# A change to a kernel

A Trainium2 kernel in raw Bass. Each change is traced through the code before it is run; then its result is given, and at the end why.

## The inputs

From the reference program:

~~~python
D_MODEL = 1024
BATCH = 1
SEQ = 512
DEPTH = 1
HEAD_DIM = 64
GROUP_WIDTH = D_MODEL // 4
MIX_WIDTH = 4 * GROUP_WIDTH
N_GROUP_HEADS = GROUP_WIDTH // HEAD_DIM
SHORT_CONV_K = 3
DSWA_CONFIGS = ((128, 1), (512, 4), (2048, 16))
POOL_WINDOWS = (2, 4, 8, 16)
POOL_GROUP = GROUP_WIDTH // len(POOL_WINDOWS)
ROPE_THETA = 500000.0
ROPE_DIM = HEAD_DIM // 4
Q_BLOCK = 128
MEM_LEN = 256
XA_HEADS = 4
XA_HEAD_DIM = D_MODEL // XA_HEADS
D_FF = ((8 * D_MODEL // 3 + 127) // 128) * 128
FFN_CONV_K = 3
RMS_EPS = 1e-6
NEG_INF = -1e30
FORGET_BIAS_INIT = 3.0
N_IN = 3 * GROUP_WIDTH + 3 * GROUP_WIDTH + 3 * GROUP_WIDTH + N_GROUP_HEADS + GROUP_WIDTH
DEPTH_2 = 2
N_A = DEPTH_2 // 2
N_B = DEPTH_2 - N_A
CHUNK = 128
D_GATE = D_MODEL
N_GROUPS = 8
GROUP_DIM = D_GATE // N_GROUPS
N_HEADS = 8
V_DIM = 2 * HEAD_DIM
QK_WIDTH = N_HEADS * 2 * HEAD_DIM
V_WIDTH = N_HEADS * V_DIM
D_FF_2 = int(math.ceil(8 * D_MODEL / 3 / 256) * 256)
EPS = 1e-6
_drawn_inputs = setup_inputs
def setup_inputs(seed=0):
    out = dict(first_inputs(seed))
    for name, value in second_inputs(seed + 1).items():
        if name != "x":
            out[name + "_2"] = value
    return out
def setup_inputs(seed=0):
    import zlib
    import numpy as np
    out = dict(_drawn_inputs(seed))
    spreads = {}
    factors = {'b_forget': 64.0,
     'pool_scale': 5.366,
     'g_xa': 8.0,
     'g_mem': 8.0,
     'g_ffn': 3.279,
     'b_norm_2': 3.349,
     'b_lambda_2': 5.808,
     'b_subln_2': 3.457}
    for name, (base, spread) in spreads.items():
        noise = np.random.default_rng([zlib.crc32(name.encode()), seed]).standard_normal(out[name].shape)
        drawn = base * np.exp(spread * noise) if base else spread * noise
        out[name] = __import__('jax').numpy.asarray(drawn.astype(out[name].dtype))
    for name, factor in factors.items():
        out[name] = (out[name] * factor).astype(out[name].dtype)
    return out
~~~

## The kernel

This version passes the check below. Parts that the changes do not touch are left out, as marked.

~~~python
import math
from contextlib import ExitStack
import numpy as np
import concourse.bass as bass
from concourse import mybir
F32 = mybir.dt.float32
F32R = mybir.dt.float32r
I32 = mybir.dt.int32
ALU = mybir.AluOpType
ACT = mybir.ActivationFunctionType
AX = mybir.AxisListType
P = 128
D = 1024
S = 512
KC = D // P
M = 256
MB = M // P
TB = S // P
HD = 64
FF = 2816
FC = FF // P
G = D // 4
GC = G // P
N_FORGET = G // HD
XA_HEADS = 4
XC = D // XA_HEADS // P
# ... lines 27 to 29 left out
MASKED = 1e30
# ... lines 31 to 38 left out
XQ_FIRST = 3
MEM_LAG = 4
DIFF_SLOTS = 4
BAND = S + S - P
# ... lines 43 to 61 left out
CAT = {}
N_CONSTS = 0
for _name, _n in CONSTS:
    CAT[_name] = N_CONSTS
    N_CONSTS += _n
TWO_PI = 2.0 * math.pi
TURN_1 = 201.0 / 32.0
TURN_2 = round((TWO_PI - TURN_1) * 2.0 ** 17) / 2.0 ** 17
TURN_3 = round((TWO_PI - TURN_1 - TURN_2) * 2.0 ** 27) / 2.0 ** 27
TURN_4 = TWO_PI - TURN_1 - TURN_2 - TURN_3
ROUNDER = 1.5 * 2.0 ** 23
PI_BELOW = 3.1415925
def bass_two_blocks(nc, weights, x_cols, mem_cols, positions, params, consts, dil_table, head_rows, alibi_table, head_picks,
# ... lines 75 to 78 left out
    def stage(name, *signals):
        return {s: sem(f"{name}_{s}") for s in signals}
    def at(const, i=None, per=0):
        return const if i is None else const + i * per
# ... lines 83 to 94 left out
    with ctx:
        def sb(name, shape, dt=F32, where=ctx):
            return where.enter_context(nc.sbuf_tensor(name, shape, dt))
# ... lines 98 to 100 left out
        w_raw = sb("w_raw", [P, 2, D])
# ... lines 102 to 104 left out
        con = sb("con", [P, N_CONSTS])
# ... lines 106 to 115 left out
        s_ctx = ExitStack()
        mix = dict(hi=sb("mix_hi", [P, KC, S], F32R, s_ctx), lo=sb("mix_lo", [P, KC, S], F32R, s_ctx))
        kv_ctx = ExitStack()
        xa = dict(hi=mix["hi"], lo=mix["lo"], k=sb("xa_k", [P, KC, M], F32, kv_ctx), v=sb("xa_v", [P, MB, D], F32, kv_ctx))
        kv_ctx.close()
        rope = dict(
            pos=sb("pos", [P, S], I32, s_ctx), ang=sb("ang", [P, S], F32, s_ctx),
            turns=sb("turns", [P, S], F32, s_ctx), red=sb("red", [P, S], F32, s_ctx),
            cos=sb("cos", [P, S], F32, s_ctx), sin=sb("sin", [P, S], F32, s_ctx),
            prod=sb("rope_prod", [P, S], F32, s_ctx), g1=sb("gate_a", [P, S], F32, s_ctx))
        m_ctx = ExitStack()
        mix.update(
            proj=sb("proj", [P, 17, S], F32, m_ctx), v=sb("mix_v", [P, TB, 2 * G], F32, m_ctx),
            dil=sb("dil", [P, BAND], F32, m_ctx),
            c_rows=sb("c_rows", [P, S], F32, m_ctx), nci=sb("nci", [P, TB, N_FORGET], F32, m_ctx))
        memory = dict(
            sq=sb("mem_sq", [P, 2, M], F32, m_ctx), acc=sb("mem_acc", [P, M], F32, m_ctx),
            rms=sb("mem_rms", [P, M], F32, m_ctx), rms_rows=sb("mem_rms_rows", [P, MB], F32, m_ctx),
            r_cols=sb("mem_r_cols", [P, M], F32, m_ctx), r_rows=sb("mem_r_rows", [P, MB], F32, m_ctx))
        m_top = ExitStack()
        rope.update(
            heads=sb("heads", [P, N_FORGET * P], F32, m_top),
            g2=sb("gate_b", [P, S], F32, m_top),
            g3=sb("gate_c", [P, S], F32, m_top), g4=sb("gate_d", [P, S], F32, m_top),
            pad=sb("pad", [P, S + 16], F32, m_top), win=sb("win", [P, S + 16], F32, m_top),
            win2=sb("win2", [P, S + 16], F32, m_top), z=sb("pooled", [P, GC, S], F32, m_top),
            pool_w=sb("pool_w", [P, GC, P], F32, m_top))
        m_top.close()
        def attention_buffers(tag, where, q_cols, k_cols, v_cols, n_e, s_cols, turned):
            names = {}
            for set_ in range(2):
                for part, cols in (("q", q_cols), ("k", k_cols), ("v", v_cols)):
                    for half in ("hi", "lo"):
                        names[f"{part}{half}{set_}"] = sb(f"{tag}_{part}_{half}{set_}", [P, cols], F32R, where)
            names["pt_hi"] = sb(f"{tag}_pt_hi", [P, 2, turned], F32R, where)
            names["pt_lo"] = sb(f"{tag}_pt_lo", [P, 2, turned], F32R, where)
            names["e"] = sb(f"{tag}_e", [P, n_e, s_cols], F32, where)
            names["least"] = sb(f"{tag}_least", [P, n_e], F32, where)
            names["sums"] = sb(f"{tag}_sums", [P, n_e], F32, where)
            names["inv"] = sb(f"{tag}_inv", [P, n_e], F32, where)
            return names
        at1 = dict(e=sb("at1_e", [P, 3, S], F32, m_ctx), least=sb("at1_least", [P, 3], F32, m_ctx),
                   sums=sb("at1_sums", [P, 3], F32, m_ctx), inv=sb("at1_inv", [P, 3], F32, m_ctx),
                   pt_hi=xg_hi[:, 4:6, :], pt_lo=xg_lo[:, 4:6, :])
# ... lines 160 to 165 left out
        def mem_split(to, c):
            return to[:, c // 2, c % 2 * M:(c % 2 + 1) * M]
        def mem_input(c):
            if c < 4:
                return squares[:, c // 2, c % 2 * M:(c % 2 + 1) * M]
# ... lines 171 to 177 stand in the diff
        ffn = dict(
            hi=sb("hid_hi", [P, FC, S], F32R, f_ctx), lo=sb("hid_lo", [P, FC, S], F32R, f_ctx),
            ua=sb("up_a", [P, S + 2], F32, f_ctx), ug=sb("up_g", [P, S + 2], F32, f_ctx),
            ta=sb("conv_a", [P, S], F32, f_ctx), tg=sb("conv_g", [P, S], F32, f_ctx),
            gate=sb("gate", [P, S], F32, f_ctx), h=sb("hid", [P, S], F32, f_ctx))
# ... lines 183 to 198 left out
        da = dict(
            v=sb("da_v", [P, TB, D], F32, d_ctx), o=sb("da_o", [P, KC, S], F32, d_ctx),
            xb_hi=sb("xb_hi", [P, KC, S], F32R, d_ctx), xb_lo=sb("xb_lo", [P, KC, S], F32R, d_ctx),
            alibi=sb("alibi", [P, BAND], F32, d_ctx), bias=sb("da_bias", [P, 2, BAND], F32, d_ctx),
# ... lines 203 to 211 left out
        ps = ctx.enter_context(nc.psum_tensor("ps", [P, 8, S], F32))
        ident = con[:, CAT["ident"]:CAT["ident"] + P]
        ones = con[:, CAT["ones"]:CAT["ones"] + P]
# ... lines 215 to 221 stand in the diff
        w_ready = sem("weights_ready")
        used = sem("units_used")
        x_ready = sem("x_ready")
# ... lines 225 to 230 left out
        r_ready = sem("r_ready")
        rows_sums_ready = sem("row_square_sums_ready")
        rows_rms_ready = sem("row_rms_ready")
        rows_ready = sem("r_rows_ready")
        w_in = stage("w_in", "evacuated", "v_ready")
        gate = stage("gate", "steps", "abs", "exp", "c", "turned", "rows")
        rot = stage("rope", "steps", "trig", "swapped", "prod", "prod_cos", "done")
        small = stage("mixer", "steps", "conv", "pooled", "product", "hi")
        mix_ready = sem("mix_ready")
        a1 = stage("at1", "staged_hi", "staged", "v_staged", "scores", "least", "exps", "inv", "probs", "turned", "pt_hi", "pt",
                   "pv", "out_hi", "bias", "bias_steps")
        a2 = stage("at2", "staged_hi", "staged", "v_staged", "scores", "least", "exps", "inv", "probs", "turned", "pt_hi", "pt",
# ... lines 243 to 247 left out
        mem = stage("mem", "hi", "lo", "sq", "summed", "sums", "rms", "r", "k_ready", "v_ready")
        xqs = stage("xq", "ready")
# ... lines 250 to 257 left out
        finals = stage("final", "scaled", "stored")
        NORM = {"mix": 0, "xa": 1, "ffn": 2, "first": 3, "a": 4, "ffn0": 5, "kv": 6, "ffn1": 7, "final": 8}
        SPLIT = {"mix": 0, "xa": 1, "ffn": 2, "first": 3, "ffn0": 4, "kv": 5, "ffn1": 6}
        ROWS = {"mix": 0, "first": 1, "a": 2, "kv": 3}
# ... lines 262 to 271 stand in the diff
                    sp.dma_start(w_raw[:, s, :], weights[bass.ds(i * 2 + s, 1), :, :].rearrange("u p n -> p (u n)")
                                 ).then_inc(w_loaded[s], 16)
            for u in range(N_UNITS // 2 * 2, N_UNITS):
                sp.wait_ge(w_ready, u - 1)
                sp.dma_start(w_raw[:, u % 2, :], weights[u]).then_inc(w_loaded[u % 2], 16)
# ... lines 277 to 281 left out
        def _(pe):
            def product(to, wh, wl, xh, xl, start, stop):
                nc.tensor.matmul(to, wh, xh, start=start, stop=False)
                nc.tensor.matmul(to, wh, xl, start=False, stop=False)
                return nc.tensor.matmul(to, wl, xh, start=False, stop=stop)
            def tile(s, k):
                return w_hi[:, s, k * P:(k + 1) * P], w_lo[:, s, k * P:(k + 1) * P]
            def panel(u, i, to, hi, lo, chunks_ready=None):
                pe.wait_ge(w_ready, at(u + 1, i, 2))
                for k in range(KC):
# ... lines 292 to 294 left out
                    mm = product(to, wh, wl, hi[:, k, :], lo[:, k, :], k == 0, k == KC - 1)
# ... lines 296 to 316 left out
            def into_residual(name, n, bank0, hi, lo, ready, chunk_ready, bank_free):
                u0 = FIRST[name]
                def unit(k, i, first, final):
# ... lines 320 to 323 left out
                    for j in range(KC):
# ... lines 325 to 327 left out
                        mm = product(ps[:, (bank0 + j) % 8, :], wh, wl, hi[:, kk, :], lo[:, kk, :], first, final)
# ... lines 329 to 353 left out
            with pe.Fori(0, 7) as i:
                for s in range(2):
                    pe.wait_ge(w_in["evacuated"], at(s + 1, i, 2))
# ... lines 357 to 392 stand in the diff
                b, h = t % 8 // 2, t % 2
                rows = slice(HD * h, HD * h + HD)
# ... lines 395 to 402 left out
            def turn(t):
# ... lines 404 to 406 left out
                for j in range(t % 8 // 2 + 1):
                    mm = nc.tensor.transpose(ps[:, 2 + t % 2, j * P:(j + 1) * P], at1["e"][:, t % 3, j * P:(j + 1) * P], ident)
                mm.then_inc(a1["turned"], 1)
            def weigh(t):
                b, h = t % 8 // 2, t % 2
                pe.wait_ge(a1["pt"], t + 1)
                if t % 8 == 0:
                    pe.wait_ge(a1["v_staged"], t // 8 + 1)
                    pe.wait_ge(mix_ready, 4 + t // 8)
                vh, vl = group_buffers(t, ("vhi", "vlo"))
                for j in range(b + 1):
                    cols = slice(j * P, (j + 1) * P)
                    mm = product(ps[:, 4 + h, b * P:(b + 1) * P], vh[:, cols], vl[:, cols],
                                 at1["pt_hi"][:, t % 2, cols], at1["pt_lo"][:, t % 2, cols], j == 0, j == b)
                mm.then_inc(a1["pv"], 1)
            def memory_half(t):
                m, half = t // 2, t % 2
                u = FIRST["mem_k"] + m
                if half == 0:
# ... lines 426 to 431 stand in the diff
                        pe.wait_ge(mem["k_ready"], m - 1)
                    if m == KC:
                        pe.wait_ge(mem["k_ready"], KC)
                    if m == KC + 4:
                        pe.wait_ge(mem["v_ready"], MB)
                if m < KC:
                    for k in range(KC // 2 * half, KC // 2 * (half + 1)):
                        wh, wl = tile(u % 2, k)
                        mm = product(ps[:, 6 + m % 2, 0:M], wh, wl, mem_split(xg_hi, k), mem_split(xg_lo, k), k == 0, k == KC - 1)
                else:
                    k = 2 * (m % 4) + half
                    cols = slice(half * S, (half + 1) * S)
                    for b in range(MB):
                        block_ = slice(b * P, (b + 1) * P)
                        mm = product(ps[:, 6 + b, :], mem_split(xg_hi, k)[:, block_], mem_split(xg_lo, k)[:, block_],
# ... lines 447 to 449 left out
                if t == 1:
                    pe.wait_ge(mem["summed"], KC)
                    nc.tensor.matmul(ps[:, 7, 0:M], ones, memory["acc"][:], start=True, stop=True)
                    for b in range(MB):
                        mm = nc.tensor.matmul(ps[:, 7, M + b:M + b + 1], memory["acc"][:, b * P:(b + 1) * P], ones[:, 0:1],
                                              start=True, stop=True)
                    mm.then_inc(mem["sums"], 1)
            for t in range(MIX_ITEMS + 5):
                if 0 <= t - 3 < MIX_ITEMS:
# ... lines 459 to 464 stand in the diff
                    weigh(t - 5)
            into_residual("w_out", KC, 0, mix["hi"], mix["lo"], mix_ready, lambda k: k + 1,
                          {0: (a1["least"], MIX_ITEMS), 2: (a1["pt"], MIX_ITEMS), 4: (mix_ready, 8),
                           6: (mem["v_ready"], 2 * MB)})
# ... lines 469 to 475 left out
            def scores(t):
# ... lines 477 to 482 left out
                for d in range(XC):
                    qc = slice(d * S + b * P, d * S + (b + 1) * P)
                    kc = slice(d * M, (d + 1) * M)
                    mm = product(ps[:, t % 2, 0:M], qh[:, qc], ql[:, qc], kh[:, kc], kl[:, kc], d == 0, d == XC - 1)
                mm.then_inc(a2["scores"], 1)
            def turn(t):
                pe.wait_ge(a2["probs"], t + 1)
                if t >= 2:
                    pe.wait_ge(a2["pt"], t - 1)
# ... lines 492 to 511 stand in the diff
                u = u0 + XQ_FIRST + j
                if t % 2 == 0:
# ... lines 514 to 516 left out
                    if j >= 2:
                        pe.wait_ge(xqs["ready"], XQ_FIRST + j - 1)
                for k in range(KC // 2 * (t % 2), KC // 2 * (t % 2 + 1)):
                    wh, wl = tile(u % 2, k)
# ... lines 521 to 536 stand in the diff
            st = ffn_stages["up"]
            hidden("up", "ffn", st, 0)
            into_residual("down", FC, 2, ffn["hi"], ffn["lo"], st["hid"], lambda k: k + 1,
                          {0: (r_ready, NORM["ffn"] + 1), 6: (st["scaled"], 2 * FC - 1), 7: (st["scaled"], 2 * FC)})
# ... lines 541 to 640 left out
                def weigh(n):
                    s, b = n // TB, n % TB
                    pe.wait_ge(a3["pt"], at(base + n + 1, c, 8))
                    if b == 0:
                        pe.wait_ge(a3["v_staged"], at(base // TB + s + 1, c, 2))
                        pe.wait_ge(a3["out"], at(base // TB + s + 1, c, 2))
                    vh, vl = at3[f"vhi{s % 2}"], at3[f"vlo{s % 2}"]
                    for j in range(b + 1):
                        cols = slice(j * P, (j + 1) * P)
                        mm = product(ps[:, 6, b * P:(b + 1) * P], vh[:, cols], vl[:, cols],
                                     at3["pt_hi"][:, n % 2, cols], at3["pt_lo"][:, n % 2, cols], j == 0, j == b)
                    mm.then_inc(a3["pv"], 1)
# ... lines 653 to 693 left out
        def _(act):
            def split(u, i=None):
                if u >= N_UNITS:
                    return
                act.wait_ge(w_loaded[u % 2], at(16 * (u // 2 + 1), i, 16))
                if u >= 2:
                    act.wait_ge(used, at(u - 1, i, 2))
                nc.scalar.activation(w_hi[:, u % 2, :], w_raw[:, u % 2, :], ACT.Copy).then_inc(w_hi_ready, 1)
            def norm_input(norm, gain, finals_only=False):
# ... lines 703 to 709 stand in the diff
                        nc.scalar.activation(xg_hi[:, c, :], x[:, c, :], ACT.Copy, scale=column(gain, c)).then_inc(xg_hi_ready, 1)
                    k = KC * n + c
# ... lines 712 to 738 left out
                    split(u0 + n + 1)
            def into_residual(name, n, norm, gain):
# ... lines 741 to 751 stand in the diff
            u0 = FIRST["w_in"]
            split(u0 + 2)
            act.wait_ge(lams["dots"], 4)
            nc.scalar.activation(lam_exp[:], lam_dot[:], ACT.Exp).then_inc(lams["exps"], 1)
            with act.Fori(0, 4) as i:
                split(u0 + 3, i)
                split(u0 + 4, i)
            act.wait_ge(w_in["evacuated"], 1)
            nc.scalar.activation(rope["g1"][0:N_FORGET, :], mix["proj"][0:N_FORGET, 0, :], ACT.Abs,
# ... lines 761 to 767 stand in the diff
                act.wait_ge(small["conv"], c + 1)
                nc.scalar.activation(mix["hi"][:, c, :], mix["proj"][:, 1 + c, :], ACT.Copy).then_inc(small["hi"], 1)
            for c in range(GC):
                act.wait_ge(small["product"], c + 1)
                nc.scalar.activation(mix["hi"][:, GC + c, :], ps[:, c, :], ACT.Copy, scale=column("pool_scale", c)).then_inc(small["hi"], 1)
            split(u0 + 21)
            split(u0 + 22)
# ... lines 775 to 784 stand in the diff
            act.dma_start(squares[:].rearrange("p a t -> p (a t)"), mem_cols[:, 0:4, :].rearrange("p c t -> p (c t)")
                          ).then_inc(loads["mem"], 16)
            act.dma_start(square_sum[:], mem_cols[:, 4:6, :].rearrange("p c t -> p (c t)")).then_inc(loads["mem"], 16)
            act.dma_start(mix["proj"][:, 0, :], mem_cols[:, 6:8, :].rearrange("p c t -> p (c t)")).then_inc(loads["mem"], 16)
            act.wait_ge(rot["done"], 4)
            act.wait_ge(w_in["evacuated"], 17)
            act.wait_ge(w_in["v_ready"], TB)
            act.wait_ge(used, FIRST["w_in"] + 2 * KC + 5)
            def stage_part(g, name, src, scale):
                to = at1[f"{name}{g % 2}"].rearrange("p (a n) -> p a n", a=src.shape[1])
# ... lines 795 to 848 left out
            for t in range(MIX_ITEMS + 6):
# ... lines 850 to 855 left out
                g = t // 8 + 1
                if t % 8 == 1 and g < 2 * GC:
# ... lines 858 to 863 stand in the diff
                memory_out(t - MEM_LAG)
            u0 = FIRST["w_out"]
# ... lines 866 to 870 left out
            if last_phase < 1:
                return
# ... lines 873 to 880 stand in the diff
            def stage_qk(g):
                if g >= 2:
                    act.wait_ge(a2["scores"], TB * (g - 1))
                stage_part(g, "khi", xa["k"][:, XC * g:XC * (g + 1), :], 1.0)
                act.wait_ge(xqs["ready"], XC * (g + 1))
# ... lines 886 to 892 stand in the diff
                if t >= 3:
                    act.wait_ge(a2["turned"], t - 2)
                act.wait_ge(a2["least"], t + 1)
# ... lines 896 to 912 stand in the diff
                if t % TB == 1 and t > 2 * TB:
                    output(t // TB - 2)
# ... lines 915 to 1111 left out
        def _(dve):
            def split(u, i=None):
                if u >= N_UNITS:
                    return
                dve.wait_ge(w_hi_ready, at(u + 1, i, 2))
                nc.vector.tensor_tensor(w_lo[:, u % 2, :], w_raw[:, u % 2, :], w_hi[:, u % 2, :].bitcast(F32),
                                        ALU.subtract).then_inc(w_ready, 1)
# ... lines 1119 to 1131 left out
            def scaled(to, bank, signal, cols=S, r=None):
                return nc.vector.tensor_tensor(to, ps[:, bank, 0:cols], r_cols[:] if r is None else r,
                                               ALU.mult).then_inc(signal, 1)
            def chunk(t, c):
                return t[:, bass.ds(c, 1), :].rearrange("p a n -> p (a n)")
# ... lines 1137 to 1144 left out
            def into_residual(name, n, norm, gain, bank0, final_splits=True):
# ... lines 1146 to 1148 left out
                for j in range(KC + 1):
                    if j < KC:
                        if j < KC - 1:
                            dve.wait_ge(proj_sums, (KC - 1) * RESIDUALS.index(name) + j + 1)
                        else:
                            dve.wait_ge(used, FIRST[name] + n)
                        nc.vector.tensor_tensor(x[:, j, :], ps[:, (bank0 + j) % 8, :], x[:, j, :],
                                                ALU.add).then_inc(x_ready, 1)
# ... lines 1157 to 1184 stand in the diff
            for h in range(2):
                a, b = (lam_in[:, (2 * h + k) * HD:(2 * h + k + 1) * HD] for k in range(2))
                nc.vector.tensor_tensor_reduce(a, a, b, 1.0, 0.0, ALU.mult, ALU.add, lam_dot[:, h:h + 1]).then_inc(lams["dots"], 1)
            nc.vector.tensor_tensor(par[:, AT["a_gain"]:AT["a_gain"] + KC], par[:, AT["g_first"]:AT["g_first"] + KC],
                                    par[:, AT["a_norm"]:AT["a_norm"] + KC], ALU.mult).then_inc(lams["dots"], 1)
            nc.vector.tensor_scalar(subln[:], column("b_subln"), 1.0 - LAMBDA_INIT, None, ALU.mult).then_inc(lams["dots"], 1)
            norm_r("mix", True)
            u0 = FIRST["w_in"]
# ... lines 1193 to 1203 stand in the diff
            counted[0] = 0
            g1, g2, g3, g4 = (t[0:N_FORGET, :] for t in (rope["g1"], rope["g2"], rope["g3"], rope["g4"]))
            def gate_steps(p):
                if p == 0:
                    step(nc.vector.tensor_scalar(g3, g2, 2.0, None, ALU.add), gate["steps"])
                    step(nc.vector.reciprocal(g1, g3), gate["steps"])
                if p == 1:
                    step(nc.vector.tensor_tensor(g3, g2, g1, ALU.mult), gate["steps"])
                    step(nc.vector.tensor_tensor(g4, g3, g3, ALU.mult), gate["steps"])
                if p == 2:
                    step(nc.vector.tensor_scalar(g1, g4, 1.0 / 15, None, ALU.mult), gate["steps"])
# ... lines 1215 to 1221 left out
                    step(nc.vector.tensor_scalar(g2, mix["proj"][0:N_FORGET, 0, :], column("b_forget", 0, slice(0, N_FORGET)),
                                                 0.0, ALU.add, ALU.min), gate["steps"])
# ... lines 1224 to 1227 left out
                if p == 7:
                    nc.vector.tensor_tensor_scan(mix["c_rows"][0:N_FORGET, :], g3, g2, 0.0, ALU.mult, ALU.add).then_inc(gate["c"], 1)
            dve.wait_ge(gate["exp"], 1)
            for p in range(8):
                dve.wait_ge(used, u0 + 10 + p)
# ... lines 1233 to 1243 stand in the diff
                    dve.wait_ge(rot["done"], c)
                nc.vector.tensor_tensor(rope["prod"][:], ps[:, 2 + c % 2, :], rope["sin"][:], ALU.mult).then_inc(rot["prod"], 1)
                nc.vector.tensor_tensor(pc, pc, rope["cos"][:], ALU.mult).then_inc(rot["prod_cos"], 1)
                dve.wait_ge(rot["prod_cos"], c + 1)
                dve.wait_ge(rot["prod"], c + 1)
                nc.vector.tensor_tensor(pc, pc, rope["prod"][:], ALU.add).then_inc(rot["done"], 1)
# ... lines 1250 to 1305 left out
                nc.vector.tensor_tensor(at1["pt_lo"][:, t % 2, 0:w], ps[:, 2 + t % 2, 0:w],
                                        at1["pt_hi"][:, t % 2, 0:w].bitcast(F32), ALU.subtract).then_inc(a1["pt"], 1)
# ... lines 1308 to 1356 left out
                return
            norm_r("xa")
            u0 = FIRST["xq"]
# ... lines 1360 to 1366 stand in the diff
                dve.wait_ge(a2["staged_hi"], n_split)
                hi, lo = (at2[f"{name}{half}{g % 2}"][:].rearrange("p (a n) -> p a n", a=src.shape[1]) for half in ("hi", "lo"))
                if scale is None:
                    return nc.vector.tensor_tensor(lo, src, hi.bitcast(F32), ALU.subtract)
                return nc.vector.scalar_tensor_tensor(out=lo, in0=src, scalar=scale, in1=hi.bitcast(F32), op0=ALU.mult,
# ... lines 1372 to 1380 left out
            def probs(t):
                k = t % 3
                dve.wait_ge(a2["exps"], t + 1)
                nc.vector.reciprocal(at2["inv"][:, k:k + 1], at2["sums"][:, k:k + 1]).then_inc(a2["inv"], 1)
                dve.wait_ge(a2["inv"], t + 1)
# ... lines 1386 to 1394 stand in the diff
                    nc.vector.tensor_tensor(xa["lo"][:, XC * h + d, :], ps[:, 4 + d, :], xa["hi"][:, XC * h + d, :].bitcast(F32),
# ... lines 1396 to 1401 stand in the diff
                    query_panel(XQ_FIRST + t // 2 - 1, 6 + (t // 2 - 1) % 2)
                if t % TB == 1 and t > 2 * TB:
# ... lines 1404 to 1624 left out
                    nc.vector.tensor_tensor(at3["pt_lo"][:, n % 2, 0:w], ps[:, 4 + n % 2, 0:w],
                                            at3["pt_hi"][:, n % 2, 0:w].bitcast(F32), ALU.subtract).then_inc(a3["pt"], 1)
# ... lines 1627 to 1663 left out
        def _(pool):
            def sum_squares(norm, sums=square_sum):
                n = NORM[norm]
                for c in range(KC):
                    k = KC * n + c
                    pool.wait_ge(sq_ready, k + 1)
                    if c == 0:
                        nc.gpsimd.tensor_copy(sums[:], squares[:, 0, :]).then_inc(summed, 1)
# ... lines 1672 to 1677 stand in the diff
            pool.dma_start(rope["heads"][:], head_rows).then_inc(loads["tables"], 16)
            pool.dma_start(mix["dil"][:], dil_table).then_inc(loads["tables"], 16)
            sum_squares("mix")
            counted = [0]
            def step(ins):
                counted[0] += 1
                ins.then_inc(small["steps"], 1)
                pool.wait_ge(small["steps"], counted[0])
# ... lines 1686 to 1697 left out
                nc.gpsimd.tensor_tensor(mix["proj"][:, 1 + c, :], b_, rope["win"][:, 0:S], ALU.mult).then_inc(small["steps"], 1)
# ... lines 1699 to 1703 left out
                step(nc.gpsimd.tensor_copy(u[:, 16:], mix["proj"][:, 7 + c, :]))
# ... lines 1705 to 1717 left out
                pool.sem_inc(small["pooled"], 1)
# ... lines 1719 to 1732 left out
                    nc.gpsimd.tensor_tensor(to, mix["proj"][:, bass.ds(1 + h + c * 2, 1), 0:w].rearrange("p a n -> p (a n)"),
                                            mix["nci"][:, b, bass.ds(h + c * 2, 1)].to_broadcast([P, w]), ALU.add).then_inc(a1["bias_steps"], 1)
# ... lines 1735 to 1806 left out
    con = np.zeros((P, N_CONSTS), np.float32)
# ... lines 1808 to 1830 left out
    alibi = np.where(dist >= 0, dist, MASKED).astype(np.float32)
    heads = np.zeros((P, N_FORGET, P), np.float32)
# ... lines 1833 to 1840 left out
    w_in = a["w_in"][0]
    g3 = 3 * G
    gate0 = 9 * G
    gate = np.zeros((D, P), np.float32)
# ... lines 1845 to 1859 left out
    weights = np.concatenate(stream, 0)
# ... lines 1861 to 1879 left out
    con, dil, alibi, heads, picks = _constants()
# ... lines 1881 to 1905 left out
~~~

## The check

Each version is built for the chip and then run in the instruction-level simulator with its race detector on. The run must end, and the outputs must be finite and agree with the reference within bounds. A version can fail by a data race, a semaphore race, a deadlock, NaN or inf, wrong values, a read of memory that it has not written, or a refusal by the build. The simulator fills memory that was never written with NaN and refuses most reads of bytes that still belong to an earlier tile.

## Change 1, to the kernel above

~~~diff
--- before.py
+++ after.py
@@ -171,7 +171,7 @@
             return (square_sum[:] if c < 6 else mix["proj"][:, 0, :])[:, c % 2 * M:(c % 2 + 1) * M]
         c_ctx = ExitStack()
         xa.update(q=sb("xa_q", [P, KC, S], F32, c_ctx))
-        at2 = attention_buffers("at2", c_ctx, XC * S, XC * M, MB * XC * P, 3, M, M)
+        at2 = attention_buffers("at2", c_ctx, XC * S, XC * M, MB * XC * P, 3, M, MB * S)
         c_ctx.close()
         s_ctx.close()
         f_ctx = ExitStack()
@@ -215,7 +215,7 @@
         causal = con[:, CAT["causal"]:CAT["causal"] + P]
         def column(name, c=0, rows=slice(0, P)):
             return par[rows, bass.ds(AT[name] + c, 1)]
-        loads = stage("loaded", "input", "con", "early", "tables", "mem", "spatial", "alibi")
+        loads = stage("loaded", "input", "rest", "con", "early", "tables", "mem", "spatial", "alibi")
         N_EARLY, N_TABLES = 2, 3
         w_loaded = [sem("weights_loaded_0"), sem("weights_loaded_1")]
         w_hi_ready = sem("weights_hi_ready")
@@ -262,10 +262,11 @@
         block = ctx.enter_context(nc.Block())
         @block.sync
         def _(sp):
-            sp.dma_start(x[:], x_cols).then_inc(loads["input"], 16)
             sp.dma_start(par[:], params).then_inc(loads["input"], 16)
-            for u in range(2):
-                sp.dma_start(w_raw[:, u, :], weights[u]).then_inc(w_loaded[u], 16)
+            sp.dma_start(x[:, 0:KC // 2, :], x_cols[:, 0:KC // 2, :]).then_inc(loads["input"], 16)
+            sp.dma_start(w_raw[:, 0, :], weights[0]).then_inc(w_loaded[0], 16)
+            sp.dma_start(x[:, KC // 2:, :], x_cols[:, KC // 2:, :]).then_inc(loads["rest"], 16)
+            sp.dma_start(w_raw[:, 1, :], weights[1]).then_inc(w_loaded[1], 16)
             with sp.Fori(1, N_UNITS // 2) as i:
                 for s in range(2):
                     sp.wait_ge(w_ready, i * 2 + (s - 1))
@@ -357,36 +358,38 @@
                     panel(u0 + 2 + s, i, ps[:, s, :], xg_hi, xg_lo)
             pe.wait_ge(w_in["evacuated"], 15)
             panel(u0 + 16, None, ps[:, 0, :], xg_hi, xg_lo)
+            pe.wait_ge(r_ready, 1)
+            pe.wait_ge(rows_ready, 1)
             for u in range(u0 + 17, u0 + 21):
                 values(u0 + 17, u, xg_hi, xg_lo, TB, (4, 5, 6, 7), 2)
-                c = u - u0 - 17
-                if c >= 2:
-                    pe.wait_ge(rot["prod"], c - 1)
-                pe.wait_ge(w_in["evacuated"], 10 + c)
-                pe.wait_ge(r_ready, 1)
-                pe.wait_ge(rows_ready, 1)
-                nc.tensor.matmul(ps[:, 2 + c % 2, :], con[:, CAT["rope_perm"]:CAT["rope_perm"] + P],
-                                 mix["proj"][:, 9 + c, :], start=True, stop=True).then_inc(rot["swapped"], 1)
-            for c in range(GC):
-                pe.wait_ge(small["pooled"], c + 1)
-                pe.wait_ge(loads["tables"], 16 * N_TABLES)
-                pe.wait_ge(w_in["evacuated"], 17)
-                nc.tensor.matmul(ps[:, c, :], rope["pool_w"][:, c, :], rope["z"][:, c, :],
-                                 start=True, stop=True).then_inc(small["product"], 1)
+                for c in {u0 + 17: (0, 1), u0 + 18: (2, 3)}.get(u, ()):
+                    pe.wait_ge(w_in["evacuated"], 10 + c)
+                    if c >= 2:
+                        pe.wait_ge(rot["prod"], c - 1)
+                    nc.tensor.matmul(ps[:, 2 + c % 2, :], con[:, CAT["rope_perm"]:CAT["rope_perm"] + P],
+                                     mix["proj"][:, 9 + c, :], start=True, stop=True).then_inc(rot["swapped"], 1)
+                if u == u0 + 18:
+                    pe.wait_ge(loads["tables"], 16 * N_TABLES)
+                    pe.wait_ge(w_in["evacuated"], 17)
+                    for c in range(GC):
+                        pe.wait_ge(small["pooled"], c + 1)
+                        nc.tensor.matmul(ps[:, c, :], rope["pool_w"][:, c, :], rope["z"][:, c, :],
+                                         start=True, stop=True).then_inc(small["product"], 1)
             pe.wait_ge(gate["c"], 1)
             pe.wait_ge(rot["prod"], 4)
             for b in range(TB):
                 mm = nc.tensor.matmul(ps[:, 2, b * N_FORGET:(b + 1) * N_FORGET], mix["c_rows"][0:N_FORGET, b * P:(b + 1) * P],
                                       ident[0:N_FORGET, 0:N_FORGET], start=True, stop=True)
             mm.then_inc(gate["turned"], 1)
-            pe.wait_ge(loads["tables"], 16 * N_TABLES)
             pe.wait_ge(mix_ready, 4)
-            for h in range(N_FORGET):
+            pe.wait_ge(w_in["v_ready"], TB)
+            def gate_rows(h):
+                if h == 2:
+                    pe.wait_ge(gate["rows"], 1)
                 if h >= 2:
                     pe.wait_ge(gate["rows"], h)
-                nc.tensor.matmul(ps[:, h % 2, :], rope["heads"][0:N_FORGET, h * P:(h + 1) * P],
+                nc.tensor.matmul(ps[:, 6 + h % 2, :], rope["heads"][0:N_FORGET, h * P:(h + 1) * P],
                                  mix["c_rows"][0:N_FORGET, :], start=True, stop=True).then_inc(gate["turned"], 1)
-            pe.wait_ge(gate["rows"], 1 + N_FORGET)
             def group_buffers(t, names):
                 return (at1[f"{name}{t // 8 % 2}"] for name in names)
             def scores(t):
@@ -426,6 +429,7 @@
                     pe.wait_ge(w_ready, u + 1)
                     if m == 0:
                         pe.wait_ge(mem["lo"], KC)
+                        pe.wait_ge(gate["rows"], 1 + N_FORGET)
                     if m == 1:
                         pe.wait_ge(mem["rms"], 2)
                     if 2 <= m < KC:
@@ -459,6 +463,8 @@
                     turn(t - 3)
                 if t < MIX_ITEMS:
                     scores(t)
+                if t < N_FORGET:
+                    gate_rows(t)
                 if 0 <= t - MEM_LAG < 4 * KC:
                     memory_half(t - MEM_LAG)
                 if t >= 5:
@@ -492,20 +498,18 @@
                 for j in range(MB):
                     mm = nc.tensor.transpose(ps[:, 2 + t % 2, j * P:(j + 1) * P], at2["e"][:, t % 3, j * P:(j + 1) * P], ident)
                 mm.then_inc(a2["turned"], 1)
-            def weigh(t):
-                h, b = t // TB, t % TB
-                pe.wait_ge(a2["pt"], t + 1)
-                if b == 0:
-                    pe.wait_ge(a2["v_staged"], h + 1)
-                    if h:
-                        pe.wait_ge(a2["out"], XC * h)
+            def weigh(h):
+                pe.wait_ge(a2["pt"], TB * (h + 1))
+                pe.wait_ge(a2["v_staged"], h + 1)
+                if h:
+                    pe.wait_ge(a2["out"], XC * h)
                 vh, vl = (at2[f"{name}{h % 2}"] for name in ("vhi", "vlo"))
                 for d in range(XC):
                     for j in range(MB):
                         vc = slice((j * XC + d) * P, (j * XC + d + 1) * P)
-                        pc = slice(j * P, (j + 1) * P)
-                        mm = product(ps[:, 4 + d, b * P:(b + 1) * P], vh[:, vc], vl[:, vc],
-                                     at2["pt_hi"][:, t % 2, pc], at2["pt_lo"][:, t % 2, pc], j == 0, j == MB - 1)
+                        pc = slice(j * S, (j + 1) * S)
+                        mm = product(ps[:, 4 + d, :], vh[:, vc], vl[:, vc], at2["pt_hi"][:, h % 2, pc], at2["pt_lo"][:, h % 2, pc],
+                                     j == 0, j == MB - 1)
                 mm.then_inc(a2["pv"], 1)
             def query_half(t):
                 j = t // 2
@@ -521,16 +525,18 @@
                     mm = product(ps[:, 6 + j % 2, :], wh, wl, xg_hi[:, k, :], xg_lo[:, k, :], k == 0, k == KC - 1)
                 if t % 2:
                     mm.then_inc(used, 1)
-            pe.wait_ge(xqs["ready"], XQ_FIRST)
+            pe.wait_ge(xqs["ready"], XC)
             for t in range(XA_ITEMS + 5):
+                if t == 3:
+                    pe.wait_ge(xqs["ready"], XQ_FIRST)
                 if 0 <= t - 3 < XA_ITEMS:
                     turn(t - 3)
                 if t < XA_ITEMS:
                     scores(t)
                 if t < 2 * (KC - XQ_FIRST):
                     query_half(t)
-                if t >= 5:
-                    weigh(t - 5)
+                if t % TB == 0 and t >= 2 * TB:
+                    weigh(t // TB - 2)
             into_residual("xo", KC, 0, xa["hi"], xa["lo"], a2["out"], lambda k: k + 1, {0: (a2["exps"], XA_ITEMS), 2: (a2["pt"], XA_ITEMS), 4: (a2["out"], KC), 6: (xqs["ready"], KC)})
             if last_phase < 2:
                 return
@@ -703,7 +709,12 @@
                 n = NORM[norm]
                 for c in range(KC):
                     if n == 0:
-                        act.wait_ge(loads["input"], 2 * 16)
+                        if c == 1:
+                            split(0)
+                        if c == 0:
+                            act.wait_ge(loads["input"], 2 * 16)
+                        if c == KC // 2:
+                            act.wait_ge(loads["rest"], 16)
                     else:
                         act.wait_ge(x_ready, KC * (n - 1) + c + 1)
                     if not finals_only:
@@ -741,11 +752,8 @@
                 splits_of(name, n, 1)
                 norm_input(norm, gain, gain is None)
                 split(FIRST[name] + n + 1)
+            act.wait_ge(loads["input"], 2 * 16)
             act.dma_start(con[:], consts).then_inc(loads["con"], 16)
-            act.wait_ge(rot["steps"], 11)
-            nc.scalar.activation(rope["sin"][:], rope["red"][:], ACT.Sin).then_inc(rot["trig"], 1)
-            nc.scalar.activation(rope["cos"][:], rope["ang"][:], ACT.Sin).then_inc(rot["trig"], 1)
-            split(0)
             norm_input("mix", "g_mix")
             split(1)
             norm_rms("mix", 2, 3)
@@ -761,7 +769,12 @@
                                  bias=column("b_forget", 0, slice(0, N_FORGET))).then_inc(gate["abs"], 1)
             act.wait_ge(gate["abs"], 1)
             nc.scalar.activation(rope["g2"][0:N_FORGET, :], rope["g1"][0:N_FORGET, :], ACT.Exp, scale=-1.0).then_inc(gate["exp"], 1)
-            with act.Fori(0, 5) as i:
+            split(u0 + 11)
+            split(u0 + 12)
+            act.wait_ge(rot["steps"], 11)
+            nc.scalar.activation(rope["sin"][:], rope["red"][:], ACT.Sin).then_inc(rot["trig"], 1)
+            nc.scalar.activation(rope["cos"][:], rope["ang"][:], ACT.Sin).then_inc(rot["trig"], 1)
+            with act.Fori(1, 5) as i:
                 split(u0 + 11, i)
                 split(u0 + 12, i)
             for c in range(GC):
@@ -775,10 +788,11 @@
             act.wait_ge(gate["turned"], 1)
             nc.scalar.activation(mix["nci"][:].rearrange("p b h -> p (b h)"), ps[:, 2, 0:TB * N_FORGET], ACT.Copy,
                                  scale=-1.0).then_inc(gate["rows"], 1)
-            act.wait_ge(mix_ready, 4)
-            for h in range(N_FORGET):
+            def gate_rows(h):
+                if h == 0:
+                    act.wait_ge(mix_ready, 4)
                 act.wait_ge(gate["turned"], h + 2)
-                nc.scalar.activation(mix["proj"][:, 1 + h, :], ps[:, h % 2, :], ACT.Copy).then_inc(gate["rows"], 1)
+                nc.scalar.activation(mix["proj"][:, 1 + h, :], ps[:, 6 + h % 2, :], ACT.Copy).then_inc(gate["rows"], 1)
             act.wait_ge(summed, KC)
             act.wait_ge(r_ready, 1)
             act.wait_ge(gate["c"], 1)
@@ -858,6 +872,8 @@
                     stage_qk(g)
                 if t % 8 == 6 and g < 2 * GC:
                     stage_v(g)
+                if t < N_FORGET:
+                    gate_rows(t)
                 if t < KC // 2:
                     memory_in(2 * t)
                     memory_in(2 * t + 1)
@@ -873,8 +889,8 @@
             split(u0 + KC + 1)
             norm_rms("xa", 6)
             u0 = FIRST["xq"]
-            for p in range(XQ_FIRST):
-                split(u0 + p + 2)
+            split(u0 + 2)
+            split(u0 + 3)
             def stage_part(g, name, src, scale):
                 to = at2[f"{name}{g % 2}"][:].rearrange("p (a n) -> p a n", a=src.shape[1])
                 nc.scalar.activation(to, src, ACT.Copy, scale=scale).then_inc(a2["staged_hi"], 1)
@@ -886,7 +902,7 @@
                 stage_part(g, "qhi", xa["q"][:, XC * g:XC * (g + 1), :], -(XC * P) ** -0.5)
             def stage_v(g):
                 if g >= 2:
-                    act.wait_ge(a2["pv"], TB * (g - 1))
+                    act.wait_ge(a2["pv"], g - 1)
                 stage_part(g, "vhi", xa["v"][:, :, XC * P * g:XC * P * (g + 1)], 1.0)
             def exp(t):
                 k = t % 3
@@ -896,17 +912,20 @@
                 nc.scalar.activation(at2["e"][:, k, :], ps[:, t % 2, 0:M], ACT.Exp, scale=-1.0, bias=at2["least"][:, k:k + 1],
                                      accum_out=at2["sums"][:, k:k + 1]).then_inc(a2["exps"], 1)
             def hi(t):
+                h, b = t // TB, t % TB
                 act.wait_ge(a2["turned"], t + 1)
-                if t >= 2:
-                    act.wait_ge(a2["pv"], t - 1)
-                nc.scalar.activation(at2["pt_hi"][:, t % 2, :], ps[:, 2 + t % 2, 0:M], ACT.Copy).then_inc(a2["pt_hi"], 1)
+                if h >= 2 and b == 0:
+                    act.wait_ge(a2["pv"], h - 1)
+                to = at2["pt_hi"][:, h % 2, :].rearrange("p (j n) -> p j n", j=MB)[:, :, b * P:(b + 1) * P]
+                nc.scalar.activation(to, ps[:, 2 + t % 2, 0:M].rearrange("p (j n) -> p j n", j=MB), ACT.Copy).then_inc(a2["pt_hi"], 1)
             def output(h):
-                act.wait_ge(a2["pv"], TB * (h + 1))
+                act.wait_ge(a2["pv"], h + 1)
                 for d in range(XC):
                     nc.scalar.activation(xa["hi"][:, XC * h + d, :], ps[:, 4 + d, :], ACT.Copy).then_inc(a2["out_hi"], 1)
             act.wait_ge(mem["v_ready"], 2 * MB)
             stage_qk(0)
             stage_v(0)
+            split(u0 + 4)
             for t in range(XA_ITEMS + 6):
                 if 0 <= t - 4 < XA_ITEMS:
                     hi(t - 4)
@@ -1157,28 +1176,13 @@
                     if j and gain is not None:
                         gained(norm, gain, j - 1)
                 split(FIRST[name] + n + 1)
-            counted = [0]
-            def step(ins, s):
-                counted[0] += 1
-                ins.then_inc(s, 1)
-                dve.wait_ge(s, counted[0])
-            dve.wait_ge(loads["early"], 16 * N_EARLY)
-            dve.wait_ge(loads["input"], 2 * 16)
-            ang, turns, red = rope["ang"][:], rope["turns"][:], rope["red"][:]
-            step(nc.vector.tensor_copy(ang, rope["pos"][:]), rot["steps"])
-            step(nc.vector.tensor_scalar(ang, ang, column("inv_freq"), None, ALU.mult), rot["steps"])
-            step(nc.vector.tensor_scalar(turns, ang, 1.0 / TWO_PI, ROUNDER, ALU.mult, ALU.add), rot["steps"])
-            step(nc.vector.tensor_scalar(turns, turns, -ROUNDER, None, ALU.add), rot["steps"])
-            for part, src in ((TURN_1, ang), (TURN_2, red), (TURN_3, red), (TURN_4, red)):
-                step(nc.vector.scalar_tensor_tensor(out=red, in0=turns, scalar=-part, in1=src, op0=ALU.mult,
-                                                    op1=ALU.add), rot["steps"])
-            step(nc.vector.tensor_scalar(red, red, PI_BELOW, -PI_BELOW, ALU.min, ALU.max), rot["steps"])
-            step(nc.vector.scalar_tensor_tensor(out=ang, in0=red, scalar=-1.0, in1=red, op0=ALU.mult, op1=ALU.max), rot["steps"])
-            step(nc.vector.tensor_scalar(ang, ang, -1.0, math.pi / 2, ALU.mult, ALU.add), rot["steps"])
-            split(0)
             for c in range(KC):
                 if c == 0:
                     dve.wait_ge(loads["input"], 2 * 16)
+                if c == 1:
+                    split(0)
+                if c == KC // 2:
+                    dve.wait_ge(loads["rest"], 16)
                 gained("mix", "g_mix", c)
             split(1)
             dve.wait_ge(loads["early"], 16 * N_EARLY)
@@ -1193,11 +1197,31 @@
             dve.wait_ge(used, u0 + 1)
             scaled(mix["proj"][:, 0, :], 0, w_in["evacuated"])
             split(u0 + 2)
-            with dve.Fori(0, 4) as i:
+            def input_panel(s, i):
+                dve.wait_ge(used, at(u0 + 2 + s, i, 2))
+                scaled(chunk(mix["proj"], at(1 + s, i, 2)), 1 - s, w_in["evacuated"])
+                split(u0 + 3 + s, i)
+            counted = [0]
+            def step(ins, s):
+                counted[0] += 1
+                ins.then_inc(s, 1)
+                dve.wait_ge(s, counted[0])
+            ang, turns, red = rope["ang"][:], rope["turns"][:], rope["red"][:]
+            input_panel(0, None)
+            step(nc.vector.tensor_copy(ang, rope["pos"][:]), rot["steps"])
+            step(nc.vector.tensor_scalar(ang, ang, column("inv_freq"), None, ALU.mult), rot["steps"])
+            step(nc.vector.tensor_scalar(turns, ang, 1.0 / TWO_PI, ROUNDER, ALU.mult, ALU.add), rot["steps"])
+            step(nc.vector.tensor_scalar(turns, turns, -ROUNDER, None, ALU.add), rot["steps"])
+            step(nc.vector.scalar_tensor_tensor(out=red, in0=turns, scalar=-TURN_1, in1=ang, op0=ALU.mult, op1=ALU.add), rot["steps"])
+            input_panel(1, None)
+            for part in (TURN_2, TURN_3, TURN_4):
+                step(nc.vector.scalar_tensor_tensor(out=red, in0=turns, scalar=-part, in1=red, op0=ALU.mult, op1=ALU.add), rot["steps"])
+            step(nc.vector.tensor_scalar(red, red, PI_BELOW, -PI_BELOW, ALU.min, ALU.max), rot["steps"])
+            step(nc.vector.scalar_tensor_tensor(out=ang, in0=red, scalar=-1.0, in1=red, op0=ALU.mult, op1=ALU.max), rot["steps"])
+            step(nc.vector.tensor_scalar(ang, ang, -1.0, math.pi / 2, ALU.mult, ALU.add), rot["steps"])
+            with dve.Fori(1, 4) as i:
                 for s in range(2):
-                    dve.wait_ge(used, at(u0 + 2 + s, i, 2))
-                    scaled(chunk(mix["proj"], at(1 + s, i, 2)), 1 - s, w_in["evacuated"])
-                    split(u0 + 3 + s, i)
+                    input_panel(s, i)
             dve.wait_ge(lams["exps"], 1)
             nc.vector.tensor_scalar(lam[:], lam_exp[:, 0:1], lam_exp[:, 1:2], LAMBDA_INIT, ALU.subtract,
                                     ALU.add).then_inc(lams["done"], 1)
@@ -1233,11 +1257,10 @@
                 scaled(mix["proj"][:, 9 + p, :], 1 - p % 2, w_in["evacuated"])
                 split(u0 + 11 + p)
                 gate_steps(p)
-            split(u0 + 19)
             dve.wait_ge(rot["trig"], 2)
             for c in range(4):
-                if c == 1:
-                    split(u0 + 20)
+                if c % 2 == 0:
+                    split(u0 + 19 + c // 2)
                 pc = mix["proj"][:, 9 + c, :]
                 dve.wait_ge(rot["swapped"], c + 1)
                 if c:
@@ -1360,7 +1383,7 @@
             def query_panel(p, bank):
                 dve.wait_ge(used, u0 + p + 1)
                 scaled(xa["q"][:, p, :], bank, xqs["ready"])
-            for p in range(XQ_FIRST):
+            for p in range(XC):
                 query_panel(p, p)
                 split(u0 + p + 2)
             def stage_part(g, n_split, name, src, scale):
@@ -1386,9 +1409,12 @@
                 nc.vector.tensor_scalar(at2["e"][:, k, :], at2["e"][:, k, :], at2["inv"][:, k:k + 1], None,
                                         ALU.mult).then_inc(a2["probs"], 1)
             def lo(t):
+                h, b = t // TB, t % TB
                 dve.wait_ge(a2["pt_hi"], t + 1)
-                nc.vector.tensor_tensor(at2["pt_lo"][:, t % 2, :], ps[:, 2 + t % 2, 0:M],
-                                        at2["pt_hi"][:, t % 2, :].bitcast(F32), ALU.subtract).then_inc(a2["pt"], 1)
+                hi_, lo_ = (at2[name][:, h % 2, :].rearrange("p (j n) -> p j n", j=MB)[:, :, b * P:(b + 1) * P]
+                            for name in ("pt_hi", "pt_lo"))
+                nc.vector.tensor_tensor(lo_, ps[:, 2 + t % 2, 0:M].rearrange("p (j n) -> p j n", j=MB), hi_.bitcast(F32),
+                                        ALU.subtract).then_inc(a2["pt"], 1)
             def output(h):
                 for d in range(XC):
                     dve.wait_ge(a2["out_hi"], XC * h + d + 1)
@@ -1396,6 +1422,8 @@
                                             ALU.subtract).then_inc(a2["out"], 1)
             stage_qk(0)
             stage_v(0)
+            query_panel(XC, XC)
+            split(u0 + XC + 2)
             for t in range(XA_ITEMS + 6):
                 panel_out = t % 2 == 0 and 0 < t <= 2 * (KC - XQ_FIRST)
                 if panel_out:
@@ -1672,6 +1700,7 @@
                     else:
                         pool.wait_ge(summed, k)
                         nc.gpsimd.tensor_tensor(sums[:], sums[:], squares[:, c % 2, :], ALU.add).then_inc(summed, 1)
+            pool.wait_ge(loads["input"], 2 * 16)
             pool.dma_start(rope["pos"][:], positions).then_inc(loads["early"], 16)
             pool.dma_start(lam_in[:], lambdas).then_inc(loads["early"], 16)
             pool.dma_start(rope["pool_w"][:], pool_blocks).then_inc(loads["tables"], 16)
~~~

### Trace

1. Hunks in order.
- `at2` `turned` goes M=256 to MB*S=1024, so `pt_hi`/`pt_lo` go from 2 KiB to 8 KiB a partition.
- New semaphore `loads["rest"]`; SP loads `x` in halves.
- PE: rope swaps and pooled products move up into the value units; `gate_rows` moves from banks 0/1 to 6/7 and into the at1 loop; its final wait moves to `memory_half` m=0; `weigh` of at2 is per head; the query wait is split.
- ACT: `split(0)` and Sin move; `gate_rows` goes into the loop; `hi`, `output` and `stage_v` count heads.
- DVE: rope steps are interleaved with `input_panel`; `split(u0+19/20)` move; `lo` is strided; panel 2 comes later.
- Pool: its DMAs wait for the input.

2. Space. The growth is 12 KiB. The sum needs left-out allocations (lines 98 to 115), so it cannot be formed.

3. Loads. `input` is raised by `par` and by `x[:, 0:4]`, 32 in all, and every waiter asks for 2*16, the full count. Chunks 4 to 7 are behind `loads["rest"]` 16 on both ACT and DVE. Each `w_loaded[s]` still gets one DMA first. Can `split(0)` at c=1 cycle? ACT has done chunk 0 by then, and DVE's `split(0)` needs only `w_hi_ready`. Closed by `if c == 1: split(0)` on both engines.

4. Rope steps. The count is 4 + 1 + 3 + 1 + 1 + 1 = 11, matching `act.wait_ge(rot["steps"], 11)`. `pos` is behind `dve.wait_ge(loads["early"], 16 * N_EARLY)`, which stays ahead. ACT reaches Sin after `split(u0 + 12)`, which needs `used` u0+11. DVE's p=0 and p=1 need only `gate["exp"]`, issued earlier, so there is no cycle. `Fori(1, 4)` continues where the unrolled trip 0 stopped.

5. Value units. Unit u0+17 is followed by swaps 0 and 1; unit u0+18 by swaps 2 and 3 and the products. DVE at c=0 splits u0+19, for which ACT needs `used` u0+18, given by unit u0+17. At c=2 it splits u0+20, which needs unit u0+18, itself needing only `w_ready` from p=7. Swap 2 waits `rot["prod"]` 1, which DVE issues at c=0. No cycle. Products in banks 0 and 1 are behind `w_in["evacuated"]` 17.

6. at2 per head. PE's t=8, 12, 16, 20 give `weigh` 0 to 3, and the range ends at 20. `weigh(0)` needs `pt` 4; `hi(3)` runs at ACT t=7, after `turn(3)` at PE t=6. `hi(8)` waits `pv` 1, which `weigh(0)` gives at PE t=8. `output` runs at t=9, 13, 17, 21 with range end 21. Item b writes columns b*128 of each 512-column block, and `weigh` reads `slice(j * S, (j + 1) * S)`: 512 fp32, one bank. `lo` overwrites only after `pt_hi`, which stood behind `pv`. Bank 2 (query panel 2) is behind `if t == 3: pe.wait_ge(xqs["ready"], XQ_FIRST)`, before `turn(0)`. Sound.

7. gate_rows, PSUM and counts. Banks 6/7 were value banks; `pe.wait_ge(w_in["v_ready"], TB)` frees them. h=2 waits `rows` 2, meaning nci and head 0's copy; h=3 waits 3. `memory_half` m=0 at PE t=4 waits 1+4=5 before writing bank 6. ACT's `gate["turned"]` h+2 counts the transpose group plus h+1 rows. The banks are safe.

8. gate_rows, SBUF operand. PE reads `rope["heads"][0:N_FORGET, h * P:(h + 1) * P]`. Whose bytes are these? `heads` is the first tensor taken from `m_top`, 4*128*4 = 2048 bytes. `m_top.close()` then frees it, and the next tensor taken is `at1_e`, [P, 3, S], 6144 bytes. Scoped allocation here is deliberate overlay: `kv_ctx` k and v (8+8 KiB) sit under the eight 2 KiB rope tensors in the same manner. So slot 0 of `at1["e"]` covers `heads`: e column n of slot 0 is heads column n.

9. What ordered them before? The four row matmuls ran ahead of the at1 loop, and `pe.wait_ge(gate["rows"], 1 + N_FORGET)` stood before `scores(0)`. So every write of `e`, which follows a score, followed all reads of `heads`. That wait is removed from there and reappears only in `memory_half` m=0, at PE t=4, after `scores(4)`.

10. Loop by hand, PE. t=0: `scores(0)`, then `gate_rows(0)` reading heads columns 0:128, with no wait inside. t=1: `scores(1)`, `gate_rows(1)` reading 128:256. t=2: `scores(2)`, `gate_rows(2)`.

11. Who writes slot 0 first, and after what? The at1 least and exp lines are left out. The printed bank-release table helps: for `w_out` bank 0 is free at `(a1["least"], MIX_ITEMS)`, while for `xo` it is free at `(a2["exps"], XA_ITEMS)`. So in at1 the score bank is finished with at the least step: the biased scores go to `e` there, before the exponent. Item 0 has b=0, and its turn reads `e[:, 0, 0:128]`, exactly head 0's columns. That write follows `a1["scores"]` 1, raised by `scores(0)`, which is issued before `gate_rows(0)`.

12. Could another edge order it? ACT's `gate_rows(0)` waits `gate["turned"]` 2, which would order a later ACT write of `e`, but not a DVE one. Pool's bias reads `mix["proj"][:, 1 + h ...]` and would order forgetting items. The roped q/k in `proj` 9 to 12 and the separate `mix["dil"]` table suggest that the dilated groups come first, needing no gate rows; the group order itself is left out. MATMULs complete in program order per the Trainium skill's TensorE page, yet that leaves `gate_rows(0)` after `scores(0)`'s increment, so the writer may start during the read. No printed line closes it.

13. Later heads: `e` slot 0 is next written by item 3 (256 columns), after `scores(3)`, behind `gate_rows(1)` on PE. Columns 256 and up are first touched by item 6. So only head 0 against item 0 is exposed.

14. Weighing. Loads, rope steps, value units, at2 regrouping and the counts hold. The remaining fault is the unordered pair: PE reading `heads` columns 0:128 in `gate_rows(0)` against the first write of `at1["e"]` slot 0. It would be met as a data race. The doubt lies in the left-out writer of `e` and in allocator placement. Forecast: failure by a data race.

Verdict before the run: it fails with a data race (chance of passing: 23 in 100).

### Result

The version failed with a data race.

~~~text
RaceCondition: Single-core race (core 0)
WRITE(at1_e) without proper synchronization with prior op READ(heads) which is PE instruction #523, but this WRITE is only synchronized with PE instructions through #522.
Prior Instruction I-393 :  PE Matmult out=[dt.float32@ps_set+3072:[[4096, 128], [1, 512]]] in=[dt.float32@c_rows_set:[[512, 4], [1, 512]], dt.float32@heads_set:[[512, 4], [1, 128]]] start_tensor_calc=True stop_tensor_calc=True tile_size=(32, 128) tile_position=(0, 0)  update:S[gate_turned]++1
Current Instruction I-6999 : DVE TENSOR_TENSOR_REDUCE_ADD_MIN wait:S[at1_scores]>=1 out=[dt.float32@at1_e_set:[[1536, 128], [1, 128]], dt.float32@at1_least_set:[[3, 128], [1, 1]]] in=[dt.float32@ps_set:[[4096, 128], [1, 128]], dt.float32@dil_set+384:[[896, 128], [1, 128]], 300000000000000000000000000000000000000, 1] isa_opcode=174 verify=True op_name=TENSOR_TENSOR_REDUCE_ADD_MIN rd1_en=True subdim=0 shape=CustomDveShape.TTSS imm2=0.0 row=2 perf_max=0 stateful=False 
~~~

## Trying a fix

Steps 8 to 11 found this fault. Prior PE instruction #523 is `gate_rows(0)` reading `heads` columns 0:128; the DVE `TENSOR_TENSOR_REDUCE_ADD_MIN` is item 0's least step, writing `at1_e` slot 0. Its `at1_scores>=1` covers PE only through #522, `scores(0)`. The read must precede that increment.

~~~diff
--- before.py
+++ after.py
@@ -462,8 +462,8 @@
                 if 0 <= t - 3 < MIX_ITEMS:
                     turn(t - 3)
+                if t < N_FORGET:
+                    gate_rows(t)
                 if t < MIX_ITEMS:
                     scores(t)
-                if t < N_FORGET:
-                    gate_rows(t)
                 if 0 <= t - MEM_LAG < 4 * KC:
                     memory_half(t - MEM_LAG)
~~~

Each head's read now precedes its item's score increment, so item 0's write follows head 0's read; items 3 and 6 follow all reads they cover. Scores 2 and 3 now stand behind `gate["rows"]` 2 and 3, raised by ACT at t=0 and t=1, which should need no later score. Bank counts and space stay unchanged. Left-out loop lines or a hidden second fault remain the risk. Chance of passing: 80 in 100.

The patched version passed the check.

The run confirms that issuing `gate_rows(t)` ahead of `scores(t)` closes the pair and that the build still ends with right values; the patched version was not run on a chip. The patch cures the fault. It orders more than item 0 needs: `scores(2)` and `scores(3)` now stand behind `gate["rows"]` 2 and 3. The try's "The read must precede that increment" is too strict: a wait for `gate["turned"]` 2 before item 0's write would also have ordered the pair. That ACT needs no later score was a guess at left-out loop lines.

## Why change 1 failed

The deciding rule, from the message, is that a write must be synchronized with the prior read of the same bytes. The Trainium skill's architecture page calls unsynchronized concurrent access to one memory a real hazard.

Before the change all four row matmuls and `pe.wait_ge(gate["rows"], 1 + N_FORGET)` stood ahead of `scores(0)`. After it, a chip could corrupt head 0's rows, though the read may start first and win.

The trace in hindsight. Steps 8 to 12 decided it: the overlay, the wait taken from ahead of `scores(0)`, and `gate_rows(0)` issued after the increment that releases item 0's write, with no other wait to order that write after the read. Step 4 is wrong that DVE's p=0 and p=1 need only `gate["exp"]`: they also wait for `used` and, in their splits, for ACT's hi halves of units u0+11 and u0+12. ACT makes those halves before it waits for `rot["steps"]`, so the step's finding of no cycle stands.

Step 11 inferred the writer of `e` from the bank-release table, since the least lines are left out; step 12 guessed that dilated groups come first. The message settles the writer: a DVE reduce reads `dil_set` and writes `at1_e`, so item 0 is a dilated one. It also bears out the overlay that step 8 derived from allocation order. Step 13's exposure of head 0 alone agrees with the reported pair, but no run tested moving head 0's matmul alone: the patched version moved all four.

To carry over. When a matmul moves past the increment that releases a later stage, list the SBUF tensors it still reads and check whether that stage writes any of the same bytes, for instance through buffers that reuse a closed scope's bytes, with no other wait to order the write after the read. Free PSUM banks alone do not settle it.
